# A change to a kernel

A Trainium2 kernel in raw Bass. Each change is traced through the code before it is run; then its result is given, and at the end why.

## The inputs

From the reference program:

~~~python
D_MODEL = 1024
BATCH = 1
SEQ = 512
DEPTH = 1
ATT_PATTERNS = ((128, 1), (512, 4), (2048, 16))
ATT_GROUPS = len(ATT_PATTERNS)
ATT_HEADS = 8
ATT_HEAD_DIM = 64
ATT_WIDTH = ATT_HEADS * ATT_HEAD_DIM
ATT_BLOCK = 128
RWKV_WIDTH = D_MODEL
RWKV_HEAD_DIM = 64
RWKV_HEADS = RWKV_WIDTH // RWKV_HEAD_DIM
DECAY_LORA = 64
AAA_LORA = 64
GATE_LORA = 160
D_FF = 2816
CONV_WIDTH = 3
N_BRANCHES = 2
ATT_IN = ATT_GROUPS * 3 * ATT_WIDTH
RWKV_IN = 3 * RWKV_WIDTH + DECAY_LORA + AAA_LORA + GATE_LORA
GATE_IN = N_BRANCHES * D_MODEL
N_IN = ATT_IN + RWKV_IN + GATE_IN
RMS_EPS = 1e-6
GN_EPS = 64e-5
CHUNK = 64
Q_BLOCK = 128
MLA_HEADS = 8
MLA_NOPE = 64
MLA_ROPE = 32
MLA_QK = MLA_NOPE + MLA_ROPE
MLA_V = 64
Q_LORA = 256
KV_LORA = 128
ROPE_BASE = 10000.0
CA_HEADS = 8
CA_HEAD_DIM = 64
LEFT_CHUNKS = 8
BAND = (LEFT_CHUNKS + 1) * CHUNK
MAX_REL = 256
MLA_WIDTH = MLA_HEADS * MLA_V
CA_WIDTH = CA_HEADS * CA_HEAD_DIM
N_GROUPS = 4
EXPERTS_PER_GROUP = 8
TOP_K = 2
EXPERT_FF = 256
def setup_inputs(seed=0):
    out = dict(first_inputs(seed))
    for name, value in second_inputs(seed + 1).items():
        if name != "x":
            out[name + "_2"] = value
    return out
def setup_inputs(seed=0):
    import zlib
    import numpy as np
    out = dict(_drawn_inputs(seed))
    spreads = {}
    factors = {'norm1_w': 2.967,
     'b_gate': 4.536,
     'w2': 7.34,
     'a0': 4.233,
     'k_k': 4.53,
     'k_a': 3.9,
     'lnx_w': 4.505,
     'lnx_b': 7.19,
     'conv_b': 3.769,
     'g_mix_2': 4.79,
     'g_q_2': 8.0,
     'g_kv_2': 8.0,
     'b_rg_2': 18.691,
     'b_re_2': 17.972,
     'g_final_2': 7.793,
     'g_ffn_2': 5.404}
    for name, (base, spread) in spreads.items():
        noise = np.random.default_rng([zlib.crc32(name.encode()), seed]).standard_normal(out[name].shape)
        drawn = base * np.exp(spread * noise) if base else spread * noise
        out[name] = __import__('jax').numpy.asarray(drawn.astype(out[name].dtype))
    for name, factor in factors.items():
        out[name] = (out[name] * factor).astype(out[name].dtype)
    return out
~~~

## The kernel

This version passes the check below. Parts that the changes do not touch are left out, as marked.

~~~python
from contextlib import ExitStack
import numpy as np
import concourse.bass as bass
from concourse import mybir
F32 = mybir.dt.float32
F32R = mybir.dt.float32r
I32 = mybir.dt.int32
ACT = mybir.ActivationFunctionType
ALU = mybir.AluOpType
AX = mybir.AxisListType
P = 128
T = 512
D = 1024
KT = D // P
R = 4
SLOT = 2048
EPS = 1e-6
GN_EPS = 64e-5
KAPPA = float(np.exp(-0.5))
# ... lines 20 to 23 left out
SLOTS = 64
# ... lines 25 to 34 left out
def shape_constants():
    p = np.arange(P)[:, None]
    parts = []
    at = {}
    def add(name, a):
        at[name] = (sum(x.shape[1] for x in parts), a.shape[1])
        parts.append(np.ascontiguousarray(a, dtype=np.float32))
    add("ident", (p == np.arange(P)[None, :]))
# ... lines 43 to 52 left out
    add("restart", np.broadcast_to((np.arange(T) % C != 0)[None, :], (P, T)))
# ... lines 54 to 56 left out
    add("rank", np.broadcast_to(8.0 - np.arange(8)[None, :], (P, 8)))
# ... lines 58 to 65 left out
    add("slots", np.broadcast_to(np.arange(SLOTS)[None, :], (P, SLOTS)))
    add("rows", np.broadcast_to(SLOTS * np.arange(32)[None, :], (P, 32)))
    return np.concatenate(parts, axis=1), at
# ... lines 69 to 99 left out
    engine = JOBS[i][2]
# ... lines 101 to 103 left out
        self.eng, self.sem, self.n, self.off = eng, sem, 0, 0
# ... lines 105 to 108 left out
    def done(self, ins):
        self.eng.wait_ge(self.sem, self(ins))
def build(nc, a, stop=99):
    with ExitStack() as ctx:
        offset_of = {}
        def sb(name, shape, dt=F32):
            offset_of[name] = -(-nc.sbuf_base // 32) * 32
            return ctx.enter_context(nc.sbuf_tensor(name, shape, dt))
        def sem(name):
            return ctx.enter_context(nc.semaphore(name))
# ... lines 119 to 124 left out
        arena = sb("arena", [P, 37888])
        ps = ctx.enter_context(nc.psum_tensor("ps", [P, 8, 512], F32))
        def area(at, *dims):
            n = int(np.prod(dims))
            v = arena[:, at:at + n]
            if len(dims) == 1:
                return v
            if len(dims) == 2:
                return v.rearrange("p (a b) -> p a b", b=dims[1])
            return v.rearrange("p (a b c) -> p a b c", b=dims[1], c=dims[2])
# ... lines 135 to 139 left out
        ident, ones, headones, eye64 = cst("ident"), cst("ones"), cst("headones"), cst("eye64")
        ACC = area(36608, 5, 256)
        ADA_TILE = [area(at, 4, 256) for at in (32512, 33536)]
        x_in = area(20480, KT, T)
        FIRST_ON_PE = FIRST["lora"]
# ... lines 145 to 168 left out
        def rounded(name, at, *shape):
            return nc.alloc_sbuf_tensor_at(name, [P, *shape], F32R, offset=at)
        H_HIGH = rounded("h_high", offset_of["arena"] + 19456 * 4, KT, T)
        H1_HIGH = rounded("h1_high", offset_of["arena"] + 24320 * 4, KT, T)
        W1_HIGH = rounded("w1_high", offset_of["arena"] + 20224 * 4, 2, SLOT)
        H_LOW = rounded("h_low", offset_of["hT"], KT, T)
        W_HIGH = rounded("w_high", offset_of["arena"] + 23552 * 4, 2, SLOT)
        WO_HIGH = rounded("w_o_high", offset_of["arena"] + 4096 * 4, 2, SLOT)
        MERGED_HIGH = rounded("merged_one_high", offset_of["arena"] + 8192 * 4, KT, T)
        MERGED_LOW = rounded("merged_one_low", offset_of["arena"] + 28416 * 4, KT, T)
        HID_HIGH = rounded("hid_high", offset_of["arena"] + 4096 * 4, FT, T)
        HID_LOW = (rounded("hid_low_first", offset_of["arena"] + 15360 * 4, 2, T),
                   rounded("hid_low_rest", offset_of["arena"] + 27648 * 4, FT - 2, T))
        W_LOW = rounded("w_low", offset_of["ring"], R, SLOT)
# ... lines 183 to 191 left out
        PROBT2 = [[area(at, T) for at in (30720, 35328)], [area(at, T) for at in (35840, 36352)]]
# ... lines 193 to 200 left out
        OUT_W_HIGH = ([rounded(f"w_small_{i}", offset_of["arena"] + (13824 + i * 1024) * 4, SLOT // 2)[:, :] for i in range(2)]
                      + [rounded(f"w_large_{i}", offset_of["arena"] + (16896 + i * SLOT) * 4, SLOT)[:, :] for i in range(2)])
        OA_HIGH = [rounded(f"oa_high_{k}", offset_of["arena"] + at * 4, T)[:, :] for k, at in enumerate((12800, 13312, 15872, 16384))]
        OA_LOW = rounded("oa_low", offset_of["arena"] + 31232 * 4, 4, T)
        OB_HIGH, OB_LOW = [rounded("ob_" + n, offset_of["arena"] + at * 4, 4, T) for n, at in (("high", 25088), ("low", 33280))]
        H3_HIGH = rounded("h3_high", offset_of["arena"] + 20992 * 4, KT, T)
        M2_HIGH, M2_LOW = [rounded("merged2_" + n, offset_of["arena"] + at * 4, KT, T) for n, at in (("high", 27136), ("low", 6656))]
# ... lines 208 to 214 left out
            size = SLOT // 2 if i < 4 or (i < 12 and i % 2 == 1) else SLOT
            high = OUT_W_HIGH[i % 2 + (2 if i >= 4 else 0)]
            return m, high[:, 0:size], ring[:, m % R, 0:size], W_LOW[:, m % R, 0:size]
        H4_HIGH, H4_LOW = [rounded("h4_" + n, offset_of["arena"] + at * 4, KT, T) for n, at in (("high", 6656), ("low", 10752))]
        IN2_W_HIGH = [rounded(f"in2_w_high_{i}", offset_of["arena"] + at * 4, SLOT)[:, :] for i, at in enumerate((18944, 20992, 14848, 28672))]
        def in2_weight(i):
            m = FIRST["in2"] + i
            size = SLOT // 2 if i == 2 else SLOT
            return m, IN2_W_HIGH[i if i < 2 else 2 + i % 2][:, 0:size], ring[:, m % R, 0:size], W_LOW[:, m % R, 0:size]
# ... lines 224 to 233 stand in the diff
        RL, LOGITS = area(12672, 4, 36), area(8192, T)
        rt_ = [area(12832 + 160 * i, 160) for i in range(12)]
        C2S = small[:, 88:96]
        mod2 = small[:, 96:144]
        rt_e = area(14880, 20)
# ... lines 239 to 245 stand in the diff
        GY, GX = area(16384, 8, D), area(24576, 4, D)
        EXPERT_W = [ring[:, (FIRST["moe"] + i) % R, :] for i in range(R)] + [area(28672 + i * SLOT, SLOT) for i in range(2)]
        SECOND_W = [area(at + i * SLOT, SLOT) for at, count in ((16384, 4), (32768, 2)) for i in range(count)]
        EPSC, GNC, ZERO, ONE, ZSINK = [small[:, i:i + 1] for i in range(5)]
        EPS_SQUARED = small[:, 16:17]
        WEIGHED = small[:, 80:88]
        SQUARES = area(16896, 4, T)
        RSTD_F = area(34304, T)
        NM, DEN = [small[:, at:at + 4].rearrange("p (a b) -> p a b", b=2) for at in (6, 10)]
# ... lines 255 to 289 left out
        ADDED_AT = {1: 0, 2: KT - 1, 4: 3 * (KT - 1)}
        SQUARED_AT = {0: 0, 1: KT, 2: 2 * KT, 4: 4 * KT, 5: 5 * KT}
        norm_scaled, norm_applied = sem("norm_scaled"), sem("norm_applied")
        SCALED_AT, APPLIED_AT = {1: 0, 3: 8, 4: 16}, {1: 0, 3: 8, 2: 16, 4: 24}
        h_high, w_high, w_low = [sem(n) for n in ("h_high_made", "weights_high_made", "weights_low_made")]
        h1_high, h1_low, w_split, w1_high = [sem(n) for n in ("h1_high_made", "h1_low_made", "weights_split", "weights_cast")]
        convd, silud, hidd = sem("conv_scaled"), sem("silu_ready"), sem("hidden_ready")
        silu_c, got_bias, got_pos, got_router = sem("silu_c"), sem("got_bias"), sem("got_positions"), sem("got_router")
        bias_row, bias_out = sem("bias_row"), sem("bias_out")
# ... lines 299 to 305 stand in the diff
        gu_done, down_made, placed, gathered, xe_ready, silu_m, mhid = [sem(n) for n in (
            "gate_up_done", "down_made", "placed", "gathered", "tokens_ready", "moe_silu", "moe_hidden")]
        expert_full = [sem("expert_" + n) for n in ("gate_even", "gate_odd", "up_even", "up_odd", "down_even", "down_odd")]
        second_full = [sem("second_" + n) for n in ("gate_even", "gate_odd", "up_even", "up_odd", "down_even", "down_odd")]
        hid_turned, hid_ready = sem("moe_hidden_turned"), sem("moe_hidden_ready")
        copied = {"A": sem("result_by_act"), "D": sem("result_by_dve")}
        y_stored = [sem("results_stored_even"), sem("results_stored_odd")]
        fetched = [sem(f"fetched{i}") for i in range(4)]
        mixed = [sem(f"mixed_{i}") for i in range(4)]
# ... lines 315 to 318 left out
        HALVES = {"lora": (0, 3), "rkv": (0, 24), "rw_out": (8, 8), "qk": (12, 12), "v": (6, 6),
# ... lines 320 to 323 left out
        for ph, _k in PHASES:
            BEFORE[ph] = {"A": na, "D": nd}
            x_, y_ = HALVES.get(ph, (0, 0))
            na, nd = na + x_, nd + y_
# ... lines 328 to 335 left out
        def bc(v, n):
            return v.unsqueeze(2).broadcast_to([v.shape[0], v.shape[1], n])
        def rep(v, n):
            return v.unsqueeze(1).broadcast_to([v.shape[0], n, v.shape[1]])
# ... lines 340 to 343 left out
        def rep2(v):
            return v.unsqueeze(1).unsqueeze(1).broadcast_to([P, 2, 4, C])
# ... lines 346 to 350 left out
        def parts1(pair, i):
            qt, hp = pair
# ... lines 353 to 362 left out
            for g, e, bank, at in ((0, 0, 4, 0), (1, 1, 1, 0), (0, 1, 4, 256), (1, 0, 0, 0), (2, 1, 3, 0), (2, 0, 2, 0)):
# ... lines 364 to 366 left out
                scores.append((e, g, q_, k_, ps[:, bank, at:at + n_[g]], offs[g], maskl[g]))
            return {"scores": scores, "ahead": 1, "bank_read": (3, 2, 3, 4, 5, 6), "tiles": len(vals[0]), "values": vals, "scale": 0.125}
        def parts_mla(pair, i):
            qt, hp = pair
# ... lines 371 to 375 left out
        def parts_band(pair, i):
            qt, hp = pair
# ... lines 378 to 389 left out
        def _(sp):
# ... lines 391 to 414 left out
            def load_ada(step):
                for i in ADA_STEPS[step]:
# ... lines 417 to 419 left out
                    rows = a[name].rearrange("(k p) c -> p k c", p=P)[:, i % 2 * 4:i % 2 * 4 + 4]
                    sp.dma_start(ADA_TILE[i % 2], rows[:, :, j * 256:j * 256 + 256]).then_inc(ada_full[i % 2], 16)
# ... lines 422 to 438 left out
            for step in range(20):
                if step in (0, 6, 12, 16):
                    load(wcols(a["w_rwkv_out"], (0, 6, 12, 16).index(step) * 256))
                load_ada(step)
# ... lines 443 to 467 left out
            with sp.Fori(0, 5) as i:
                for j in range(R):
                    m = first + j
                    sp.wait_ge(half_done, i * (2 * R) + (2 * (m - R) + 2))
                    up_load(m, bass.ds(i * (R * P) + j * P, P))
            for j in range(20, 22):
                m = first + j
                sp.wait_ge(half_done, 2 * (m - R) + 2)
                up_load(m, bass.ds(j * P, P))
# ... lines 477 to 512 left out
            for part, w, c_ in PARTS:
                for e in range(2):
                    sp.wait_ge(half_done, 2 * (n[0] - R) + 2 * min(2 * part + e, R - 1) + 2)
                    expert_load(EXPERT_W[2 * part + e], w, c_, bass.ds(e, 1), expert_full[2 * part + e])
            for part, w, c_ in PARTS:
                for e in range(2):
                    expert_load(SECOND_W[2 * part + e], w, c_, bass.ds(2 + e, 1), second_full[2 * part + e])
            for part, w, c_ in PARTS:
                sp.wait_ge(*((gu_done, 3), (gu_done, 4), (down_made, 2))[part])
                for e in range(2):
                    expert_load(EXPERT_W[2 * part + e], w, c_, bass.ds(4 + e, 1), expert_full[2 * part + e])
            for part, w, c_ in PARTS:
                sp.wait_ge(*((gu_done, 7), (gu_done, 8), (down_made, 4))[part])
                for e in range(2):
                    expert_load(EXPERT_W[2 * part + e], w, c_, bass.ds(6 + e, 1), expert_full[2 * part + e])
            sp.wait_ge(rounds_ready, 1)
            rounds = sp.value_load(NRD[0:1, 0:1].bitcast(I32), min_val=1, max_val=T // SLOTS)
            with sp.Fori(2, rounds * 8) as q:
                quad = sp.snap(q % 8, min_val=0, max_val=7)
                for j in range(2):
                    pair = q * 2 + j
                    for part, w, c_ in PARTS:
                        sp.wait_ge(*((gu_done, pair * 2 + 1), (gu_done, pair * 2 + 2), (down_made, pair + 1))[part])
                        for e in range(2):
                            expert_load(EXPERT_W[2 * part + e], w, c_, bass.ds(quad * 4 + (2 * j + e), 1), expert_full[2 * part + e])
# ... lines 538 to 543 left out
        def _(pe):
# ... lines 545 to 591 left out
            for i in range(len(FIRST_W)):
                pe.wait_ge(first_summed, i + 1)
                for hf in range(2):
                    at = 2 * (FIRST_ON_PE + i) + hf
                    mm = pe.matmul(ps[:, 7, at:at + 1], FIRST_SUM[:, i, hf * P:hf * P + P], ones[:, 0:1], start=True, stop=True)
# ... lines 597 to 756 left out
            def columns_of(step):
                for i in ADA_STEPS[step] if step >= 0 else ():
# ... lines 759 to 779 left out
            def out_half(w, hf, bank, pieces, first_piece):
                wl, wh = w
                n_ = len(pieces)
                for k, (_, high, low) in enumerate(pieces):
                    pe.wait_ge(piece_low, first_piece + k + 1)
                    for i_, (w_, x_) in enumerate(((wl, high), (wh, low), (wh, high))):
                        mm = pe.matmul(ps[:, bank, :], w_[:, k, hf * P:hf * P + P], x_,
# ... lines 787 to 806 left out
            def split_half(wl, wh, hf, bank):
                for k in range(KT):
                    for i_, (w_, x_) in enumerate(((wl, H1_HIGH), (wh, H_LOW), (wh, H1_HIGH))):
                        mm = pe.matmul(ps[:, bank, :], w_[:, k, hf * P:hf * P + P], x_[:, k, :],
# ... lines 811 to 820 left out
            def token_major(phase, count):
                drain_psum(pe, phase)
                for t in range(count):
                    wl, wh = split_slot()
                    for hf in range(2):
                        hh = 2 * t + hf
                        alternate(phase, hh)
                        for tt in range(2):
                            tok = (2 * hf + tt) * P
                            for k in range(KT):
                                for i_, (w_, x_) in enumerate(((wh, H_LOW), (wl, H1_HIGH), (wh, H1_HIGH))):
                                    mm = pe.matmul(ps[:, hh % 4, tt * 256:tt * 256 + 256], x_[:, k, tok:tok + P],
# ... lines 833 to 861 left out
            def attend(u0, parts_of, prob, probT, gates_beside=0):
                def scores(i):
                    pt = parts_of(pairs[i], i)
                    for x, (e, g, q_, k_, out, at, mask) in enumerate(pt["scores"]):
# ... lines 866 to 870 left out
                def turn(i):
                    n_ = parts_of(pairs[i], i)["tiles"]
                    for e in range(2):
                        pe.wait_ge(probbed, 2 * (u0 + i) + e + 1)
                        for t_ in range(n_):
# ... lines 876 to 880 left out
                            mm = pe.transpose(ps[:, 5 + g % 2, t_ % 4 * P:t_ % 4 * P + P],
                                              prob[i % 2][e][:, t_ * P:t_ * P + P], ident)
# ... lines 883 to 921 left out
            for t in range(4):
                m = slot()
                for hf in range(2):
# ... lines 925 to 930 left out
                    for k in range(KT):
                        if hh == 0:
                            pe.wait_ge(merged_low, k + 1)
                        for i_, (w_, x_) in enumerate(((wl, MERGED_HIGH), (wh, MERGED_LOW), (wh, MERGED_HIGH))):
                            mm = pe.matmul(ps[:, hh % 4, :], w_[:, k, hf * P:hf * P + P], x_[:, k, :],
# ... lines 936 to 940 left out
            def up_slot(m, fv, hbase):
                pe.wait_ge(w_low, fv)
                for g in range(2):
# ... lines 944 to 947 left out
                    for k in range(KT):
                        if m == first and g == 0:
                            applied(1, k)
                        for i_, (w_, x_) in enumerate(((wl, H_HIGH), (wh, H_LOW), (wh, H_HIGH))):
                            mm = pe.matmul(ps[:, (2 * (m - first) + g) % 4, :], w_[:, k, :], x_[:, k, :],
# ... lines 953 to 957 left out
            with pe.Fori(0, 5) as i:
# ... lines 959 to 962 left out
            for mm_ in range(4):
                for part, kts in enumerate((8, 8, 6)):
# ... lines 965 to 969 left out
                    for hf in range(2):
# ... lines 971 to 975 left out
                        for k in range(kts):
# ... lines 977 to 980 left out
                            for i_, (w_, x_) in enumerate(((wl, HID_HIGH[:, kt, :]), (wh, x_low), (wh, HID_HIGH[:, kt, :]))):
                                mm = pe.matmul(ps[:, hh % 4, :], w_[:, k, hf * P:hf * P + P], x_,
# ... lines 983 to 996 left out
            for t in range(7):
                wl, wh = in2_slot(t)
                for hf in range(1 if t == 2 else 2):
                    alternate("in2", o)
                    for k in range(KT):
                        if o == 0:
                            applied(3, k)
                        for i_, (w_, x_) in enumerate(((wl, H4_HIGH), (wh, H4_LOW), (wh, H4_HIGH))):
                            mm = pe.matmul(ps[:, o % 4, :], w_[:, k, hf * P:hf * P + P], x_[:, k, :],
# ... lines 1006 to 1008 left out
            for t in range(7, 9):
                wl, wh = in2_slot(t)
                for hf in range(2):
                    alternate("in2", o)
                    for tt in range(2):
                        tok = (2 * hf + tt) * P
                        for k in range(KT):
                            for i_, (w_, x_) in enumerate(((wh, H4_LOW), (wl, H4_HIGH), (wh, H4_HIGH))):
                                mm = pe.matmul(ps[:, o % 4, tt * 256:tt * 256 + 256], x_[:, k, tok:tok + P], w_[:, k, :],
# ... lines 1018 to 1095 left out
            for g in range(8):
# ... lines 1097 to 1099 left out
                for k in range(4):
                    mm = pe.transpose(ps[:, 4 + g % 2, k * P:k * P + P], hT[:, g % 2 * 4 + k, tt * P:tt * P + P], ident)
                mm.then_inc(h2_made, 1)
                if g == 1:
                    pe.wait_ge(logits_copied, 1)
                    for t_ in range(4):
                        mm = pe.transpose(ps[:, 7, t_ * 36:t_ * 36 + 36], LOGITS[0:36, t_ * P:t_ * P + P], ident[0:36, 0:36])
                    mm.then_inc(logits_turned, 1)
            pe.wait_ge(selected, 1)
            for tt in range(4):
                for t_ in range(tt + 1):
                    mm = pe.matmul(ps[:, 6, tt * 32:tt * 32 + 32], BEF if t_ == tt else ones, SEL[:, t_, :],
                                   start=(t_ == 0), stop=(t_ == tt))
            mm.then_inc(ranked, 1)
            for t_ in range(4):
                mm = pe.matmul(ps[:, 3, 0:32], ones, SEL[:, t_, :], start=(t_ == 0), stop=(t_ == 3))
            mm.then_inc(counted, 1)
# ... lines 1117 to 1160 stand in the diff
                for e in range(2):
                    pe.wait_ge(full_[4 + e], loaded)
                for c in range(2):
                    for f in range(2):
                        for e in range(2):
                            w = weights[4 + e].rearrange("p (k c) -> p k c", c=D)
# ... lines 1167 to 1177 stand in the diff
                    mm = pe.transpose(ps[:, MIX_BANK[k], tt * P:tt * P + P], GX[:, tt, k * P:k * P + P], ident)
                    if tt == 3:
                        mm.then_inc(mix_turned, 1)
            pe.wait_ge(freed["D"], BEFORE["moe"]["D"] + 1)
            norm_sum(5)
        @block.scalar
        def _(act):
            lg = Link(act, logged)
            act.wait_ge(got_const, 32)
            def norm_square(k, ready, value):
                act.wait_ge(ready, value)
# ... lines 1189 to 1211 left out
            for i, (dst, rows) in enumerate(((LOW, P), (GLO, P), (GLO2, 32))):
                act.wait_ge(half_done, 2 * FIRST["lora"] + (1, 2, 4)[i])
                act.activation(dst[0:rows], ps[0:rows, i, :], ACT.Identity,
                               scale=OMU[0:rows, 24 + i:25 + i], bias=ZERO[0:rows]).then_inc(scaled, 1)
# ... lines 1216 to 1221 left out
            act.activation(ZSINK, ZERO, ACT.Copy).then_inc(lora_ready, 1)
# ... lines 1223 to 1227 left out
            def empty_copied(q, name, dst):
                for g in range(2):
                    made_wait(q, name, g)
                    act.activation(dst(g), pair_bank(name, g), ACT.Copy).then_inc(emptA, 1)
            for q in range(4):
# ... lines 1233 to 1272 left out
                for g in range(2):
                    made_wait(q, "h", g)
                    act.activation(ST[:, 4 * g:4 * g + 4, 2 * q:2 * q + 2, :].rearrange("p c s k -> p s c k"),
                                   chunks2(pair_bank("h", g)), ACT.Copy).then_inc(emptA, 1)
# ... lines 1277 to 1310 left out
            for k in range(KT):
                act.activation(H1_HIGH[:, k, :], hT[:, k, :], ACT.Copy).then_inc(h1_high, 1)
            def cast_weights(i):
# ... lines 1314 to 1319 left out
                act.activation(W1_HIGH[:, m % 2, :], ring[:, m % R, :], ACT.Copy).then_inc(w1_high, 1)
# ... lines 1321 to 1325 left out
            for i in range(12):
                act.wait_ge(half_done, 2 * FIRST["qk"] + 2 * i + 1)
                act.activation(QK[:, 2 * i, :], ps[:, 2 * i % 4, :], ACT.Copy).then_inc(freed["A"], 1)
                cast_weights(i + 2)
            for i in range(6):
                act.wait_ge(half_done, 2 * FIRST["v"] + 2 * i + 1)
                act.activation(VT[:, 0:2, i * 256:i * 256 + 256], ps[:, 2 * i % 4, :].rearrange("p (a b) -> p a b", b=256),
                               ACT.Copy).then_inc(freed["A"], 1)
# ... lines 1334 to 1343 left out
            def lat_gate_copy():
# ... lines 1345 to 1347 left out
                act.activation(LAT_GATE[i], ps[:, 4, :], ACT.Copy).then_inc(freed["A"], 1)
            def out_weight_high(i):
                if i >= 16:
                    return
                m, high, full_, _ = out_weight(i)
# ... lines 1353 to 1355 left out
                act.activation(high, full_, ACT.Copy).then_inc(out_w_high, 1)
            def high_piece(piece):
                act.activation(piece[1], piece[0], ACT.Copy).then_inc(piece_high, 1)
            def attend(u0, parts_of, prob, probT, gates_beside=False, split_beside=False):
# ... lines 1360 to 1366 left out
                def copies(i, e):
# ... lines 1368 to 1371 left out
                    for t_ in range(0, n_, 4):
# ... lines 1373 to 1376 left out
                        act.activation(probT[i % 2][e][:, t_ * P:(t_ + k) * P], ps[:, 5 + g % 2, 0:k * P],
                                       ACT.Copy).then_inc(turnedS, 1)
# ... lines 1379 to 1395 left out
            def wo_cast(t):
# ... lines 1397 to 1402 left out
                act.activation(WO_HIGH[:, t % 2, :], ring[:, m % R, :], ACT.Copy).then_inc(wo_high, 1)
            act.wait_ge(outed, 16)
            for i in range(8):
                act.wait_ge(freed["D"], BEFORE["at_out"]["D"] + i + 1)
                act.activation(MERGED_HIGH[:, i, :], merged[:, i, :], ACT.Copy).then_inc(merged_high, 1)
# ... lines 1408 to 1410 left out
            def weights_high(j, i=0):
                m = up_first + j
                act.wait_ge(full[m % R], full_value(m) + 32 * i)
                act.activation(W_HIGH[:, j % 2, :], ring[:, m % R, :], ACT.Copy).then_inc(w_high, 1)
            def down_weights_high(d):
# ... lines 1416 to 1419 left out
                act.activation(W_HIGH[:, d % 2, 0:size], ring[:, m % R, 0:size], ACT.Copy).then_inc(w_high, 1)
# ... lines 1421 to 1428 left out
            for k in range(KT + 1):
# ... lines 1430 to 1433 left out
                if k >= 1:
                    act.wait_ge(logged, h_value[k - 1])
                    act.activation(H_HIGH[:, k - 1, :], hT[:, k - 1, :], ACT.Copy).then_inc(h_high, 1)
# ... lines 1437 to 1449 left out
            def up_col(tap, g, jj, cb):
                base = (COL_AT["conv_w"] + tap * 44 if tap < 3 else COL_AT["conv_b"]) + g * FT
                i = cb(jj)
                return cols[:, base + i:base + i + 1] if isinstance(i, int) else cols[:, bass.ds(i + base, 1)]
# ... lines 1454 to 1458 left out
            with act.Fori(0, 4) as i:
# ... lines 1460 to 1475 left out
            def in2_weight_high(i):
                if i >= 9:
                    return
                m, high, full_, _ = in2_weight(i)
# ... lines 1480 to 1482 left out
                act.activation(high, full_, ACT.Copy).then_inc(in2_w_high, 1)
# ... lines 1484 to 1497 left out
            for k in range(KT + 1):
# ... lines 1499 to 1502 left out
                if k >= 1:
                    act.wait_ge(logged, h_value[k - 1])
                    act.activation(H4_HIGH[:, k - 1, :], hT[:, k - 1, :], ACT.Copy).then_inc(h4_high, 1)
# ... lines 1506 to 1510 left out
            def psum_out(phase, o, dst, src, v):
                act.wait_ge(half_done, 2 * FIRST[phase] + v)
                act.activation(dst, src, ACT.Copy).then_inc(freed["A"], 1)
# ... lines 1514 to 1578 left out
            for g in range(8):
                act.wait_ge(h2_made, g + 1)
                act.activation(H2T[:, g // 2, g % 2 * 512:g % 2 * 512 + 512], ps[:, 4 + g % 2, :], ACT.Copy).then_inc(h2_ready, 1)
            act.wait_ge(h2_ready, 8)
            for hf in range(2):
                for tt in range(4):
                    act.activation(H2_HIGH[:, tt, hf * 512:hf * 512 + 512], H2T[:, tt, hf * 512:hf * 512 + 512],
                                   ACT.Copy).then_inc(h2_high, 1)
            act.activation(SINK[:, 0:1], ZERO, ACT.Copy).then_inc(copied["A"], 1)
            for b in range(2):
                act.activation(SINK[:, 2 + b:3 + b], ZERO, ACT.Copy).then_inc(y_stored[b], 16)
# ... lines 1590 to 1623 stand in the diff
                norm_square(k, freed["D"], BEFORE["moe"]["D"] + k + 1)
            norm_root(5)
        @block.gpsimd
        def _(pool):
            if stop < 1:
                return
            for q in range(4):
                for li, b in enumerate(LEVELS):
                    for g in range(2):
                        if li == 0:
# ... lines 1634 to 1641 left out
            def weights_low(j, value):
                pool.wait_ge(w_high, value)
# ... lines 1644 to 1647 left out
            with pool.Fori(0, 5) as i:
# ... lines 1649 to 1663 left out
            pool.tensor_copy(BROW[0:8, 0:255], BROW[0:8, 255:256].broadcast_to([8, 255])).then_inc(pool_link, 1)
            pool.wait_ge(pool_link, 1)
            pool.dma_start(a["bias_scratch"][:, 0:16, :], BROW[0:8, :].unsqueeze(1).broadcast_to([8, 16, 640])).then_inc(bias_out, 16)
            pool.wait_ge(bias_out, 16)
            for i in range(8):
                pool.dma_start(BT[16 * i:16 * i + 16], bass.AP(a["bias_scratch"].tensor, 127 - 16 * i, [[639, 16], [P * 640, 8], [1, T]])).then_inc(got_bias, 16)
# ... lines 1670 to 1678 left out
            rounds = pool.value_load(NRD[0:1, 0:1].bitcast(I32), min_val=1, max_val=T // SLOTS)
            with pool.Fori(0, rounds) as r:
                pool.wait_ge(indexed, r + 1)
                for b in range(2):
                    pool.wait_ge(y_stored[b], r * 128 + 144)
                pool.tensor_tensor(SINK[:, 10:11], ZERO, ZERO, ALU.add).then_inc(round_held, 1)
                for tt in range(4):
                    for w in range(2):
                        pool.indirect_dma_start(GY[:, 2 * tt + w, :], None, a["y_scratch"],
                                                bass.IndirectOffsetOnAxis(ap=IDX[:, 2 * tt + w:2 * tt + w + 1], axis=0)).then_inc(fetched[tt], 16)
                pool.wait_ge(round_held, r + 1)
        @block.vector
        def _(dve):
            lk = Link(dve, dve_link)
            tt, ts, stt = dve.tensor_tensor, dve.tensor_scalar, dve.scalar_tensor_tensor
# ... lines 1694 to 1701 left out
            lk.done(ts(OMU, col("mu", 0, 27), -1.0, 1.0, ALU.mult, ALU.add))
            ts(OKA, col("k_a", 0, 8), -1.0, 1.0, ALU.mult, ALU.add).then_inc(consts_made, 1)
            def add_rows(j, w, c, first):
                if first and j >= 5:
                    dve.wait_ge(columned, j - 4)
                for k in range(len(c)):
                    if first and k == 0:
                        ins = ts(ACC[:, j % 5, :], w[:, 0, :], c[0], None, ALU.mult)
# ... lines 1710 to 1713 left out
            def ada_rest(step):
                for i in ADA_STEPS[step]:
# ... lines 1716 to 1722 left out
            def gain(m, which, w):
                lk.done(ts(GAIN, m[:, which * 24 + 8:which * 24 + 16], 1.0, None, ALU.add))
# ... lines 1725 to 1729 left out
            for i, w in enumerate(FIRST_W):
                dve.wait_ge(first_full[i], 16)
                lk.done(ts(FIRST_SUM[:, i, :], w[:, 0, :], col("c", 0), None, ALU.mult))
# ... lines 1733 to 1745 left out
            def shift(dst, bank, mu, rows=P):
# ... lines 1747 to 1749 left out
                stt(dst[0:rows, 1:T], ps[0:rows, bank, 0:T - 1], mu[0:rows], dst[0:rows, 1:T],
                    ALU.mult, ALU.add).then_inc(freed["D"], 1)
            for i, (dst, rows) in enumerate(((LOW, P), (GLO, P), (GLO2, 32))):
                shift(dst, i, col("mu", 24 + i), rows)
# ... lines 1754 to 1770 left out
            for q in range(4):
# ... lines 1772 to 1781 left out
                for s in range(2):
# ... lines 1783 to 1785 left out
                    lk.done(ts(t_[9], t_[1], col("k_k", 2 * q + s), None, ALU.mult))
                    tt(t_[10], t_[9], t_[9], ALU.mult).then_inc(chan, 1)
                for s in range(2):
                    made_wait(q, "ssq", s)
                    ts(tmp[s][10], ps[:, job_bank("ssq", s), :], 1e-24, None, ALU.max).then_inc(emptD, 1)
                    add_previous(2 + s)
                for s in range(2):
# ... lines 1793 to 1796 left out
                    lk.done(ts(t_[10], t_[4], col("k_a", j), OKA[:, j:j + 1], ALU.mult, ALU.add))
# ... lines 1798 to 1905 left out
            def out_weight_low(i):
                if i >= 16:
                    return
                _, high, full_, low = out_weight(i)
                dve.wait_ge(out_w_high, i + 1)
                tt(low, full_, high.bitcast(F32), ALU.subtract).then_inc(out_w_low, 1)
# ... lines 1912 to 1916 left out
            def attend(u0, parts_of, prob, OT, split_beside=False):
                def peaks(i):
# ... lines 1919 to 1922 left out
                    for x, (e, g, _, _, out, at, mask) in enumerate(pt["scores"]):
                        dve.wait_ge(scored, SCORED[u] + pt["bank_read"][x])
                        dve.tensor_tensor_reduce(out=prob[i % 2][e][:, at:at + mask.shape[1]], in0=out, in1=mask,
# ... lines 1926 to 1932 left out
                    ts(NM[:, i % 2, :], peak, -pt["scale"], None, ALU.mult).then_inc(peaked, 1)
                def denominators(i):
                    dve.wait_ge(probbed, 2 * (u0 + i) + 2)
                    lk.done(dve.reciprocal(RD, DEN[:, i % 2, :]))
                    tt(DIAG, rep(ident, 2), bc(RD, P), ALU.mult).then_inc(diag_made, 1)
# ... lines 1938 to 1988 left out
            def in2_weight_low(i):
                if i >= 9:
                    return
                _, high, full_, low = in2_weight(i)
                dve.wait_ge(in2_w_high, i + 1)
                tt(low, full_, high.bitcast(F32), ALU.subtract).then_inc(in2_w_low, 1)
# ... lines 1995 to 2023 left out
            def up_slot(jj, cb, lbase):
# ... lines 2025 to 2036 left out
                high, low = ((HID_HIGH[:, i, :], HID_LOW[0][:, i, :]) if isinstance(i, int) else
                             [v.rearrange("p a t -> p (a t)") for v in (HID_HIGH[:, bass.ds(i, 1), :], HID_LOW[1][:, bass.ds(i - 2, 1), :])])
# ... lines 2039 to 2043 left out
            def up_col(tap, g, jj, cb):
                base = COL_AT["conv_w"] + tap * 44 + g * FT
                i = cb(jj)
                return cols[:, base + i:base + i + 1] if isinstance(i, int) else cols[:, bass.ds(i + base, 1)]
# ... lines 2048 to 2050 left out
            with dve.Fori(0, 5) as i:
# ... lines 2052 to 2073 left out
            C2 = float(np.float32(int((2 * np.pi - C1) * 2 ** 22) / 2 ** 22))
            C3 = float(2 * np.pi - C1 - C2)
            PI_ = float(np.nextafter(np.float32(np.pi), np.float32(0)))
            lk.done(dve.tensor_copy(ANG[:, 2, :], ANG[:, 3, :].bitcast(I32)))
            lk.done(ts(ANG[:, 2, :], ANG[:, 2, :], cst("freq"), None, ALU.mult))
            for i_, quarter in enumerate((0.0, 0.25)):
                o_, tr = ANG[:, i_, :], ANG[:, 3, :]
                lk.done(ts(tr, ANG[:, 2, :], 1.0 / (2 * np.pi), quarter, ALU.mult, ALU.add))
                lk.done(ts(tr, tr, ROUND, -ROUND, ALU.add, ALU.add))
# ... lines 2083 to 2085 left out
                lk.done(ts(o_, o_, quarter * 2 * np.pi, PI_, ALU.add, ALU.min))
                ins = ts(o_, o_, -PI_, None, ALU.max)
# ... lines 2088 to 2092 left out
            lk.done(ts(SIN, ANG[:, 0, :], cst("rotsign"), None, ALU.mult))
# ... lines 2094 to 2136 left out
            ts(ONE, ZERO, 1.0, None, ALU.add).then_inc(band_ready, 1)
# ... lines 2138 to 2176 left out
            rank = lambda k: cst("rank")[:, 0:k].unsqueeze(1).broadcast_to([P, 4, k])
# ... lines 2178 to 2203 left out
            lk.done(ts(W1, ex[:, :, 4], 1.0, None, ALU.add))
# ... lines 2205 to 2214 left out
            def low_tokens(hf):
                for tt_ in range(4):
                    dve.wait_ge(h2_high, 4 * hf + tt_ + 1)
                    tt(H2_LOW[:, tt_, hf * 512:hf * 512 + 512], H2T[:, tt_, hf * 512:hf * 512 + 512],
                       H2_HIGH[:, tt_, hf * 512:hf * 512 + 512].bitcast(F32), ALU.subtract).then_inc(h2_low, 1)
            low_tokens(0)
            dve.wait_ge(ranked, 1)
            dve.wait_ge(counted, 1)
            lk.done(dve.tensor_copy(RK, ps[:, 6, 0:128].rearrange("p (t e) -> p t e", e=32)))
            lk.done(dve.tensor_reduce(NRD[:, 1:2], ps[:, 3, 0:32], AX.X, ALU.max))
            lk.done(ts(NRD[:, 1:2], NRD[:, 1:2], 1.0 / SLOTS, (SLOTS - 1.0) / SLOTS - 0.5 + 0.5 / SLOTS, ALU.mult, ALU.add))
            lk.done(ts(NRD[:, 1:2], NRD[:, 1:2], ROUND, -ROUND, ALU.add, ALU.add))
            dve.tensor_copy(NRD[:, 0:1].bitcast(I32), NRD[:, 1:2]).then_inc(rounds_ready, 1)
# ... lines 2228 to 2243 stand in the diff
                lk.done(tt(SEL, F_, RK, ALU.mult))
                red(two(RANK2)[:, :, w], SEL, ALU.add)
                lk.done(tt(F_, F_, rep(ROWS, 4), ALU.mult))
                red(two(ROW0)[:, :, w], F_, ALU.add)
            lk.done(dve.memset(GX, 0.0))
            dve.wait_ge(rounds_ready, 1)
            rounds = dve.value_load(NRD[0:1, 0:1].bitcast(I32), min_val=1, max_val=T // SLOTS)
            def mix_second(r, tt_):
                dve.wait_ge(half_mixed, r * 4 + (tt_ + 1))
                stt(GX[:, tt_, :], GY[:, 2 * tt_ + 1, :], WGT_IN[:, 2 * tt_ + 1:2 * tt_ + 2], GX[:, tt_, :],
                    ALU.mult, ALU.add).then_inc(mixed[tt_], 1)
            with dve.Fori(0, rounds) as r:
                ts(RANK_IN, RANK2, 0.0, SLOTS - 1.0, ALU.max, ALU.min).then_inc(round_link, 1)
                dve.wait_ge(round_link, r * 5 + 1)
                tt(IDX, RANK_IN, ROW0, ALU.add).then_inc(indexed, 1)
                tt(WGT_IN, RANK_IN, RANK2, ALU.is_equal).then_inc(round_link, 1)
                dve.wait_ge(round_link, r * 5 + 2)
                tt(WGT_IN, WGT_IN, WGT, ALU.mult).then_inc(round_link, 1)
                ts(RANK2, RANK2, -float(SLOTS), None, ALU.add).then_inc(round_link, 1)
# ... lines 2263 to 2271 stand in the diff
                        dve.wait_ge(hid_turned, pair + 1)
                        dve.tensor_copy(MHT.rearrange("p f s -> p (f s)"), ps[:, 6, 0:256]).then_inc(hid_ready, 1)
# ... lines 2274 to 2280 stand in the diff
                    dve.wait_ge(fetched[tt_], r * 32 + 32)
                    stt(GX[:, tt_, :], GY[:, 2 * tt_, :], WGT_IN[:, 2 * tt_:2 * tt_ + 1], GX[:, tt_, :],
                        ALU.mult, ALU.add).then_inc(half_mixed, 1)
                    if tt_ >= 1:
                        mix_second(r, tt_ - 1)
                mix_second(r, 3)
            for k in range(KT):
                dve.wait_ge(mix_turned, k + 1)
                stt(xT[:, k, :], ps[:, MIX_BANK[k], :], mod2[:, 40 + k:41 + k], xT[:, k, :], ALU.mult, ALU.add).then_inc(freed["D"], 1)
# ... lines 2290 to 2292 left out
def kernel(**inputs):
# ... lines 2294 to 2303 left out
    aps["y_scratch"] = nc.dram_tensor("y_scratch", (32 * SLOTS, D), F32, kind="Internal").ap()
# ... lines 2305 to 2339 left out
~~~

## The check

Each version is built for the chip and then run in the instruction-level simulator with its race detector on. The run must end, and the outputs must be finite and agree with the reference within bounds. A version can fail by a data race, a semaphore race, a deadlock, NaN or inf, wrong values, a read of memory that it has not written, or a refusal by the build. The simulator fills memory that was never written with NaN and refuses most reads of bytes that still belong to an earlier tile.

## Change 1, to the kernel above

~~~diff
--- before.py
+++ after.py
@@ -224,10 +224,8 @@
         H2T = area(4096, 4, D)
         H2_HIGH = rounded("h2_high", offset_of["hT"], 4, D)
         H2_LOW = rounded("h2_low", offset_of["arena"] + 4096 * 4, 4, D)
-        PICKS = rounded("picks", offset_of["arena"] + 10240 * 4, 2, 4, 2 * SLOTS)
-        TOK = area(36864, 2, 512)
-        TOK_BANK = (7, 0)
-        XE = area(8192, 2, 8, 2 * SLOTS)
+        PICKS = rounded("picks", offset_of["arena"] + 10240 * 4, 4, 4 * SLOTS)
+        XE = [[area(at, 2, 4 * SLOTS) for at in (8192, 8704, 9216, 9728)], [area(at, 2, 4 * SLOTS) for at in (36864, 37376, 15872, 32768)]]
         SG, MH, MHT = area(11264, 256), area(11520, 256), area(11776, 2, 2 * SLOTS)
         YO = area(12288, 2, D)
         WR, BRT = area(12288, KT, 36), area(12576, 36)
@@ -239,7 +237,7 @@
         MCON = area(14912, 224)
         BEF, SLOT_NO, ROWS = MCON[:, 0:128], MCON[:, 128:192], MCON[:, 192:224]
         SEL, F1, F2 = [area(15136 + 128 * i_, 4, 32) for i_ in range(3)]
-        RK, RM = area(15520, 4, 32), area(15648, 4, 34)
+        RK, RM = area(15520, 4, 32), area(15648, 4, 36)
         NRD, SINK = area(15844, 4), area(15848, 12)
         IDX = area(15796, 8).bitcast(mybir.dt.uint32)
         WGT, ROW0, RANK2, RANK_IN, WGT_IN = [area(15804 + 8 * i_, 8) for i_ in range(5)]
@@ -299,7 +297,6 @@
         lat_sq, lat_sum, lat_root, lat_ready = [sem("latent_" + n) for n in ("squared", "summed", "rooted", "ready")]
         angled, rotated, band_ready = sem("angled"), sem("sines"), sem("band_ready")
         h2_high, h2_low = sem("h2_high_made"), sem("h2_low_made")
-        tok_copied, tok_turned = sem("tokens_copied"), sem("tokens_turned")
         logits_copied, logits_turned = sem("logits_copied"), sem("logits_turned")
         routed, route_exp, h2_made, h2_ready, selected, ranked, counted, rounds_ready, indexed = [sem(n) for n in (
             "logits_made", "route_exp", "h2_made", "h2_ready", "selected", "ranked", "counted", "rounds_ready", "indexed")]
@@ -1117,44 +1114,51 @@
             pe.wait_ge(h2_ready, 8)
             pe.wait_ge(rounds_ready, 1)
             rounds = pe.value_load(NRD[0:1, 0:1].bitcast(I32), min_val=1, max_val=T // SLOTS)
-            def gather(value, par, hf):
-                pe.wait_ge(placed, value)
+            def gather(k):
                 for tt in range(4):
                     for i_, x_ in enumerate((H2_LOW, H2_HIGH)):
-                        mm = pe.matmul(ps[:, hf, :], PICKS[:, par, tt, :], x_[:, tt, hf * 512:hf * 512 + 512],
+                        rows = x_[:, tt, :].rearrange("s (p k) -> s k p", k=KT)
+                        mm = pe.matmul(ps[:, k // 2 % 2, k % 2 * 256:k % 2 * 256 + 256], rows[:, k, :], PICKS[:, tt, :],
                                        start=(tt == 0 and i_ == 0), stop=(tt == 3 and i_ == 1))
-                mm.then_inc(gathered, 1)
-            tok_rows = TOK.rearrange("s h c -> s (h c)").rearrange("s (p k) -> s k p", k=KT)
-            def turn_tokens(value, hf):
-                pe.wait_ge(tok_copied, value)
-                for k in range(4):
-                    mm = pe.transpose(ps[:, TOK_BANK[hf], k * P:k * P + P], tok_rows[:, hf * 4 + k, :], ident)
-                mm.then_inc(tok_turned, 1)
-            for hf in range(2):
-                pe.wait_ge(h2_low, 4 * hf + 4)
-                gather(2, 0, hf)
-            for hf in range(2):
-                turn_tokens(2, hf)
-            def expert_pair(pair, j, weights, full_, loaded):
-                pe.wait_ge(xe_ready, pair * 2 + 2)
+                if k % 2:
+                    mm.then_inc(gathered, 1)
+            pe.wait_ge(h2_low, 8)
+            pe.wait_ge(placed, 4)
+            for k in range(KT):
+                if k in (4, 6):
+                    pe.wait_ge(xe_ready, k // 2 - 1)
+                gather(k)
+            def expert_pair(step, j, par, pair, weights, full_, loaded):
+                if j == 0:
+                    pe.wait_ge(xe_ready, step * 4 + 3)
                 for part in range(2):
                     for k in range(KT):
+                        if j == 0 and part == 0 and k == 6:
+                            pe.wait_ge(xe_ready, step * 4 + 4)
                         for e in range(2):
                             if k == 0:
                                 pe.wait_ge(full_[2 * part + e], loaded)
                             w = weights[2 * part + e].rearrange("p (k c) -> p k c", c=256)
                             mm = pe.matmul(ps[e * SLOTS:(e + 1) * SLOTS, 2 + part, 0:256],
-                                           XE[:, j, k, e * SLOTS:(e + 1) * SLOTS], w[:, k, :],
+                                           XE[par][k // 2][:, k % 2, (2 * j + e) * SLOTS:(2 * j + e + 1) * SLOTS], w[:, k, :],
                                            start=(k == 0), stop=(k == KT - 1))
                     mm.then_inc(gu_done, 1)
-                gather(pair * 2 + 4, 1 - j, 0)
-                gather(pair * 2 + 4, 1 - j, 1)
+                if j == 0:
+                    pe.wait_ge(placed, step * 4 + 8)
+                    gather(0)
+                    gather(1)
+                else:
+                    pe.wait_ge(xe_ready, step * 4 + 5)
+                    gather(4)
                 pe.wait_ge(mhid, pair + 1)
                 for f in range(2):
                     mm = pe.transpose(ps[:, 6, f * P:f * P + P], MH[:, f * P:f * P + P], ident)
                 mm.then_inc(hid_turned, 1)
-                turn_tokens(pair * 2 + 4, 0)
-                turn_tokens(pair * 2 + 4, 1)
+                if j == 0:
+                    gather(2)
+                    gather(3)
+                else:
+                    gather(5)
                 pe.wait_ge(hid_ready, pair + 1)
                 pe.wait_ge(copied["A"], pair + 1)
                 pe.wait_ge(copied["D"], pair + 1)
@@ -1167,11 +1171,19 @@
                             mm = pe.matmul(ps[e * SLOTS:(e + 1) * SLOTS, 4 + c, :], MHT[:, f, e * SLOTS:(e + 1) * SLOTS],
                                            w[:, f, c * 512:c * 512 + 512], start=(f == 0), stop=(f == 1))
                 mm.then_inc(down_made, 1)
-            expert_pair(0, 0, EXPERT_W, expert_full, 16)
-            expert_pair(1, 1, SECOND_W, second_full, 16)
-            with pe.Fori(1, rounds * 8) as q:
-                for j in range(2):
-                    expert_pair(q * 2 + j, j, EXPERT_W, expert_full, q * 32 + j * 16)
+                if j:
+                    pe.wait_ge(xe_ready, step * 4 + 6)
+                    gather(6)
+                    gather(7)
+            expert_pair(0, 0, 0, 0, EXPERT_W, expert_full, 16)
+            expert_pair(0, 1, 0, 1, SECOND_W, second_full, 16)
+            for j in range(2):
+                expert_pair(1, j, 1, 2 + j, EXPERT_W, expert_full, 32 + 16 * j)
+            with pe.Fori(1, rounds * 4) as q:
+                for par in range(2):
+                    for j in range(2):
+                        expert_pair(q * 2 + par, j, par, q * 4 + (2 * par + j), EXPERT_W, expert_full, q * 64 + (32 * par + 16 * j))
+            pe.wait_ge(xe_ready, rounds * 32 + 4)
             for tt in range(4):
                 pe.wait_ge(mixed[tt], rounds)
                 for k in range(KT):
@@ -1590,34 +1602,30 @@
             act.wait_ge(rounds_ready, 1)
             rounds = act.value_load(NRD[0:1, 0:1].bitcast(I32), min_val=1, max_val=T // SLOTS)
             ybuf = a["y_scratch"].rearrange("(e t) d -> t e d", t=2 * SLOTS)
-            def copy_tokens(value, hf):
+            def tokens(value, par, quarter):
                 act.wait_ge(gathered, value)
-                act.activation(TOK[:, hf, :], ps[:, hf, :], ACT.Copy).then_inc(tok_copied, 1)
-            def tokens(value, par, hf):
-                act.wait_ge(tok_turned, value)
-                act.activation(XE[:, par, 4 * hf:4 * hf + 4].rearrange("p k s -> p (k s)"), ps[:, TOK_BANK[hf], :],
-                               ACT.Copy).then_inc(xe_ready, 1)
-            copy_tokens(1, 0)
-            copy_tokens(2, 1)
-            tokens(1, 0, 0)
-            tokens(2, 0, 1)
+                act.activation(XE[par][quarter].rearrange("p k s -> p (k s)"), ps[:, quarter % 2, :], ACT.Copy).then_inc(xe_ready, 1)
+            for quarter in range(4):
+                tokens(quarter + 1, 0, quarter)
             with act.Fori(0, rounds) as r:
-                with act.Fori(0, 8) as i:
-                    for j in range(2):
-                        pair = r * 16 + i * 2 + j
+                with act.Fori(0, 4) as i:
+                    for par, j in ((0, 0), (0, 1), (1, 0), (1, 1)):
+                        pair = r * 16 + i * 4 + (2 * par + j)
+                        quarters = r * 32 + i * 8 + (4 * par + 5)
                         act.wait_ge(gu_done, pair * 2 + 3)
                         act.activation(SG, ps[:, 2, 0:256], ACT.Silu).then_inc(silu_m, 1)
-                        copy_tokens(pair * 2 + 3, 0)
-                        copy_tokens(pair * 2 + 4, 1)
-                        tokens(pair * 2 + 3, 1 - j, 0)
-                        tokens(pair * 2 + 4, 1 - j, 1)
+                        tokens(quarters + 2 * j, 1 - par, 2 * j)
+                        if j == 0:
+                            tokens(quarters + 1, 1 - par, 1)
                         act.wait_ge(down_made, pair + 2)
-                        act.wait_ge(y_stored[j], r * 128 + i * 16 + 16)
+                        act.wait_ge(y_stored[j], r * 128 + i * 32 + (16 * par + 16))
                         act.activation(YO[:, j, 0:512], ps[:, 4, :], ACT.Copy).then_inc(copied["A"], 1)
                         act.wait_ge(copied["A"], pair + 2)
                         act.wait_ge(copied["D"], pair + 2)
-                        act.dma_start(ybuf[:, bass.ds(i * 2 + j, 1), :].rearrange("t e d -> t (e d)"),
+                        act.dma_start(ybuf[:, bass.ds(i * 4 + (2 * par + j), 1), :].rearrange("t e d -> t (e d)"),
                                       YO[:, j, :]).then_inc(y_stored[j], 16)
+                        if j:
+                            tokens(quarters + 3, 1 - par, 3)
                 for tt in range(4):
                     act.wait_ge(mixed[tt], r + 1)
             for k in range(KT):
@@ -2228,16 +2236,16 @@
             far = 4096.0
             lk.done(stt(RM[:, :, 0:32], SEL, -far, RK, ALU.mult, ALU.add))
             lk.done(ts(RM[:, :, 0:32], RM[:, :, 0:32], far, None, ALU.add))
-            lk.done(ts(RM[:, :, 32:34], RM[:, :, 0:2], -float(SLOTS), None, ALU.add))
+            lk.done(ts(RM[:, :, 32:36], RM[:, :, 0:4], -float(SLOTS), None, ALU.add))
             ts(SINK[:, 4:5], ZERO, 1.0, None, ALU.add).then_inc(copied["D"], 1)
             ts(SINK[:, 6:7], ZERO, 1.0, None, ALU.add).then_inc(down_made, 1)
             ts(SINK[:, 8:9], ZERO, 1.0, None, ALU.add).then_inc(gu_done, 2)
-            def place(col_, par, second):
+            def place(col_, which):
                 rank_ = RM[:, :, col_:col_ + 1] if isinstance(col_, int) else RM[:, :, bass.ds(col_, 1)]
-                tt(PICKS[:, par, :, second * SLOTS:(second + 1) * SLOTS], SLOT_NO.unsqueeze(1).broadcast_to([P, 4, SLOTS]),
+                tt(PICKS[:, :, which * SLOTS:(which + 1) * SLOTS], SLOT_NO.unsqueeze(1).broadcast_to([P, 4, SLOTS]),
                    rank_.broadcast_to([P, 4, SLOTS]), ALU.is_equal).then_inc(placed, 1)
-            place(0, 0, 0)
-            place(1, 0, 1)
+            for which in range(4):
+                place(which, which)
             low_tokens(1)
             two = lambda ap: ap.rearrange("p (t w) -> p t w", w=2)
             for w, F_ in enumerate((F1, F2)):
@@ -2263,9 +2271,10 @@
                 with dve.Fori(0, 8) as i:
                     for j in range(2):
                         pair = r * 16 + i * 2 + j
-                        dve.wait_ge(down_made, pair + 1)
-                        for second in range(2):
-                            place(i * 4 + (2 * j + 2 + second), 1 - j, second)
+                        if j == 0:
+                            dve.wait_ge(gathered, r * 32 + i * 4 + 4)
+                            for which in range(4):
+                                place(i * 4 + (4 + which), which)
                         dve.wait_ge(gu_done, pair * 2 + 4)
                         dve.wait_ge(silu_m, pair + 1)
                         tt(MH, ps[:, 3, 0:256], SG, ALU.mult).then_inc(mhid, 1)
@@ -2274,7 +2283,7 @@
                         dve.wait_ge(down_made, pair + 2)
                         dve.wait_ge(y_stored[j], r * 128 + i * 16 + 16)
                         dve.tensor_copy(YO[:, j, 512:D], ps[:, 5, :]).then_inc(copied["D"], 1)
-                dve.wait_ge(placed, r * 32 + 34)
+                dve.wait_ge(placed, r * 32 + 36)
                 ts(RM, RM, -float(SLOTS), None, ALU.add).then_inc(round_link, 1)
                 dve.wait_ge(round_link, r * 5 + 5)
                 for tt_ in range(4):
~~~

### Trace

1. Hunks in order.
 - Buffers: PICKS becomes [P,4,256]. TOK and TOK_BANK go. XE becomes eight separate areas of 512 words.
 - RM grows from 4×34 to 4×36.
 - Semaphores `tok_copied` and `tok_turned` go.
 - PE: `gather(k)` makes transposed tokens directly in banks 0/1. `expert_pair` gains step and par, and new waits on `xe_ready` and `placed`. The loop takes two steps (four pairs) per trip, and a final `xe_ready` wait is added.
 - ACT: one `tokens` copy per quarter; the loop becomes four trips of four pairs.
 - DVE: RM columns 32:36, `place(col_, which)` four times per step, waiting on `gathered`, and the `placed` total becomes 36.

2. Addresses, in words.
 - XE[0] fills 8192 to 10240. PICKS is 1024 words, 10240 to 11264, where SG begins.
 - XE[1] takes 36864–37376, 37376–37888 (the arena's end), 15872–16384 and 32768–33280.
 - SINK ends at 15860 and GY starts at 16384, so the third area lies between them.
 - RM ends at 15648+144 = 15792, and IDX starts at 15796.
 - LOGITS (8192–8704) is read by PE transposes issued before any gather; ACT writes XE[0][0] after `gathered` 1. The skill's TensorE page says matmuls complete in program order, so that reuse is ordered.
 - Any areas in the left-out lines 255–289 cannot be checked.

3. Does XE[1][3] at 32768 trample SECOND_W[4], which is `area(32768, SLOT)` holding pair 1's down weights?
 - Its first write is `tokens(quarters + 3, 1 - par, 3)` at par 0, j 1, r = i = 0.
 - Before it on ACT stands `act.wait_ge(down_made, pair + 2)` with pair 1, so 3.
 - DVE seeds `down_made` with 1, pair 0 makes 2 and pair 1 makes 3. PE waited on `second_full[4]` before that product, so both the load and the reads are finished.
 - The other three areas of XE[1] lie outside SECOND_W, whose last word is 36863.

4. Operands of `gather`.
 - The stationary operand `rows[:, k, :]` is 128 tokens by 128 channels p*8+k, step 8. The moving operand PICKS[:, tt, :] is 128 by 256. The output is [128,256] in half a bank.
 - Both operands are F32R, written under F32R names by ACT, DVE and `place`.
 - The result is out[p, slot] for channel p*8+k, the layout that the old `"s (p k) -> s k p"` transposes gave. PICKS is 0/1, so the products do not change.
 - The stationary step is an element step along the partition. The Trainium skill does not list a step limit on a float32r stationary operand.

5. Two accumulation groups share a bank: k=0 and k=1 in bank 0.
 - k=1 starts with `start=True`, which clears bits of the whole bank. By the skill's PSUM page only bits go, not data. Group k=0 has had its eight matmuls by then and adds nothing more, so its sums stand.
 - gather(4) and gather(5) have transposes into bank 6 between them, which is another bank.

6. Counts of `gathered` and `xe_ready`.
 - Prologue: four of each. k=4 waits `xe_ready` 1 and k=6 waits 2, so banks 0 and 1 are emptied before reuse.
 - Step s issues four more, reaching 4s+5 to 4s+8.
 - ACT's `quarters` is r*32+i*8+4*par+5. With s = 8r+2i+par that is 4s+5. Calls use +0, +1, +2 (j=1) and +3, with quarters 0, 1, 2, 3 to match.
 - Trip r=0, i=3, par=1: s=7, 24+9 = 33 = 4·7+5. Correct.

7. Can a gather overwrite an unread bank?
 - gather(0),(1) in bank 0: PE waited `step * 4 + 3`, so quarter 2 of the current data is copied.
 - gather(2),(3) in bank 1: `step * 4 + 4` at k=6.
 - gather(4),(5): `step * 4 + 5`. gather(6),(7): `step * 4 + 6`.
 - Each is the count of that bank's previous copy.

8. XE reuse: ACT in step s writes XE[1-par], last read in step s−1. Its first such write follows `gu_done >= pair*2+3` with pair 2s. With the seed of 2, that is the gate product of pair 2s, issued after every read of step s−1. PE reads XE[par][k//2] columns (2j+e)*64, matching the four picks; k=6 and 7 come after the fourth quarter.

9. PICKS has a single copy now. Is it rewritten under a gather?
 - DVE waits `gathered >= r*32+i*4+4`, i.e. 4s+4, which is gather(7) for step s's data: the last reader.
 - PE waits `placed >= step*4+8`; the prologue's 4 and s+1 sets of four make 4s+8.
 - Columns i*4+4+which reach 35 at i=7, inside RM's 36. Columns 32:36 are columns 0:4 less SLOTS, as the next round needs.
 - The RM update waits 4+32(r+1) = r*32+36. The next place follows `round_link` r*5+5.
 - In the prologue, PE waits `h2_low` 8 before any gather, and DVE issues `low_tokens(1)` without needing PE, so no cycle there.

10. Removed waits. DVE no longer waits `down_made >= pair+1` at the top.
 - MH is written after `gu_done` pair*2+4, which follows the earlier transposes of MH on PE.
 - MHT is written after `hid_turned` pair+1; PE issued the previous down product before that transpose.
 - PE at j=1 no longer waits `xe_ready` before gate matmuls. Banks 2 and 3 were read before `mhid` of the previous pair: DVE's product needed SG from bank 2 and read bank 3. PE waited on that `mhid`.
 - SG: ACT rewrites it after the gate of the next pair, again behind `mhid`.

11. Deadlock, step s.
 - PE at j=0 does gate and up, then waits `placed`. DVE's placement needs only 4s+4 gathers, already issued at the end of the previous step, and DVE's earlier copy needs a down product already made.
 - ACT does silu before `tokens`, so `mhid` does not wait for gather(2). Quarter 1 needs gather(3), issued before the down product. ACT then waits for down.
 - At j=1 quarter 2 needs gather(5), which follows `mhid`; silu came first. Quarter 3 comes after the YO copy and needs gather(7), which needs only quarter 1.
 - PE's next step waits 4s+7, then 4s+8 at k=6; beyond gather(7), ACT's path to the latter needs only pair 2s+1's down product, DVE's copy and the earlier store of that j. No cycle.
 - At a round's end ACT waits `mixed`, after all quarters were copied; PE's next gate needs nothing from it, and DVE's mix needs only Pool and the stores.

12. Weights and stores.
 - Pair p≥2 needs `expert_full` of 16p: `32 + 16 * j` for pairs 2 and 3; q*64+32par+16j = 16(4q+2par+j) after. The loop spans q=1 to 4·rounds−1, so pairs 4 to 16·rounds−1.
 - ACT's `y_stored` wait r*128+i*32+16par+16 is 16 per earlier store of that j plus the seed 16; DVE's form agrees.
 - The store index i*4+2par+j is the pair within the round.
 - DVE's seeds of `gu_done` and `down_made` still precede the `placed` increments that PE waits on, so they stay ordered before PE's own.

13. End: `rounds * 32 + 4` is 4 plus 4 for each of 8·rounds steps, so ACT's last reads of banks 0/1 precede the mix transposes. The last step waits `placed` 32·rounds+4, and DVE makes exactly that. MIX_BANK is defined in left-out lines.

14. No fault found. The riskiest new access is ACT's write of XE[1][3] over SECOND_W's down weights, closed by `act.wait_ge(down_made, pair + 2)`. What remains is the strided float32r stationary operand, and unseen users of 15872–16384. The forecast is a pass.

Verdict before the run: it passes the check (chance of passing: 87 in 100).

### Result

The version passed the check. It also gave the right result on a Trainium2 chip.

## Why change 1 passed

A near version failed with a data race:

~~~text
PsumBankConflict: PSUM bank conflict (core 0): PE WRITE(ps) and the earlier Activation READ(ps) both use PSUM bank 1, partitions 0-31, and nothing orders them: the earlier instruction is Activation instruction #937 and engine PE is only synchronized with Activation instructions through #935.
Prior Instruction I-15131 : ACT Activation wait:S[gathered]>=R[Activation_tmp_15128] out=[dt.float32@arena_set+9728:[[37888, 128], [1, 512]]] in=[dt.float32@ps_set+512:[[4096, 128], [1, 512]], 0, 1, 0] func=ActivationFunctionType.Copy  update:S[tokens_ready]++1
[cut]
~~~

From that version to this one:

~~~diff
--- before.py
+++ after.py
@@ -1173,5 +1173,5 @@
                 mm.then_inc(down_made, 1)
                 if j:
-                    pe.wait_ge(xe_ready, step * 4 + 7)
+                    pe.wait_ge(xe_ready, step * 4 + 6)
                     gather(6)
                     gather(7)
@@ -1184,4 +1184,5 @@
                     for j in range(2):
                         expert_pair(q * 2 + par, j, par, q * 4 + (2 * par + j), EXPERT_W, expert_full, q * 64 + (32 * par + 16 * j))
+            pe.wait_ge(xe_ready, rounds * 32 + 4)
             for tt in range(4):
                 pe.wait_ge(mixed[tt], rounds)
~~~

The easiest place to break is the end of the run. On the last step ACT issues the store `act.dma_start(ybuf` and only afterwards `tokens(quarters + 3, 1 - par, 3)`, which reads bank 1. PE's `pe.wait_ge(mixed[tt], rounds)` reaches back through DVE's `fetched` and Pool's `y_stored` to that store, so it does not cover the later copy. Inside the loop the next step's wait of `step * 4 + 4` covers it; after the last step there is no next step.

The line that keeps it right is `pe.wait_ge(xe_ready, rounds * 32 + 4)`: four prologue copies, plus four for each of 8·rounds steps.

The near version lacked it. Its message shows ACT's read at `ps_set+512` (bank 1) into `arena_set+9728`, which is XE[0][3], the quarter-3 copy of a par 1 step. PE was synchronized only through #935, not #937. In that version PE's last own `xe_ready` wait was `step * 4 + 7`, one short of 4s+8. The PE instruction is cut from the message; it is likely a mix transpose, though MIX_BANK is left out and does not confirm it.

The rule that nothing may leave two engines unordered on one bank and quadrant stands in the message and on the skill's PSUM page.

The trace in hindsight. The forecast was right. Step 13 decided it: it counted 4 plus 4 for each of 8·rounds steps and tied the added wait to the mix transposes, the likely place where the near version raced. It rested on the left-out MIX_BANK; the near version's message makes bank 1 likely there. Step 14 ranked the write of XE[1][3] as riskiest; that access is closed by `down_made` 3, as step 3 counted.



The passing simulator run settles, for that check, step 2's doubt about unseen users of the new areas, and that the build takes step 4's strided float32r stationary operand. The separate chip run gave the right result with that operand.

To carry over. When a pipelined loop refills PSUM banks one step ahead, check that the first later user of those banks waits for the last copy out of them, since the loop's own next-step waits are absent after the final trip.
